# A change to a kernel

A Trainium2 kernel in raw Bass. Each change is traced through the code before it is run; then its result is given, and at the end why.

## The inputs

From the reference program:

~~~python
D_MODEL = 1024
BATCH = 1
SEQ = 512
DEPTH = 2
EPS = 1e-6
ROPE_THETA = 10000.0
NEG = -1e30
TINY = 1e-30
Q_BLOCK = 128
NSA_HEADS = 8
NSA_KV_GROUPS = 2
NSA_HEAD_DIM = 64
CMP_BLOCK = 32
CMP_STRIDE = 16
CMP_HIDDEN = 4 * NSA_HEAD_DIM
SLC_BLOCK = 64
SLC_TOPK = 16
N_LOCAL_FORCED = 2
FORCE_BONUS = 1e4
SLC_Q_BLOCK = 64
WINDOW = 512
MLA_HEADS = 8
MLA_Q_LORA = 256
MLA_KV_LORA = 128
MLA_NOPE = 64
MLA_ROPE = 32
MLA_V = 64
D_FF = 4 * D_MODEL
NSA_Q_COLS = NSA_HEADS * NSA_HEAD_DIM
NSA_KV_COLS = 2 * NSA_KV_GROUPS * NSA_HEAD_DIM
NSA_GATE_COLS = 3 * NSA_HEADS
IN_SPLITS = (NSA_Q_COLS, NSA_KV_COLS, NSA_KV_COLS, NSA_KV_COLS, NSA_GATE_COLS,
             MLA_Q_LORA, MLA_KV_LORA, MLA_ROPE, D_MODEL, D_MODEL)
IN_COLS = sum(IN_SPLITS)
kernel_name = 'hybrid_nsa_mla_gated_block'
_gather_bg = jax.vmap(jax.vmap(lambda t, i: t[i]))
_drawn_inputs = setup_inputs
def setup_inputs(seed: int = 0) -> dict:
    key = jax.random.key(seed)
    ks = jax.random.split(key, 20)
    L = DEPTH
    hd = NSA_HEAD_DIM
    def nrm(k, shape, scale):
        return jax.random.normal(k, shape, jnp.float32) * scale
    def gain(k, shape):
        return 1.0 + nrm(k, shape, 0.02)
    return {
        'x': nrm(ks[0], (BATCH, SEQ, D_MODEL), 1.0),
        'attn_norm': gain(ks[1], (L, D_MODEL)),
        'w_in': nrm(ks[2], (L, D_MODEL, IN_COLS), D_MODEL ** -0.5),
        'cmp_pe': nrm(ks[3], (L, 2, CMP_BLOCK, hd), 0.1),
        'cmp_w1': nrm(ks[4], (L, 2, CMP_BLOCK * hd, CMP_HIDDEN), (CMP_BLOCK * hd) ** -0.5),
        'cmp_w2': nrm(ks[5], (L, 2, CMP_HIDDEN, hd), CMP_HIDDEN ** -0.5),
        'nsa_w_o': nrm(ks[6], (L, NSA_Q_COLS, D_MODEL), NSA_Q_COLS ** -0.5),
        'mla_q_norm': gain(ks[7], (L, MLA_Q_LORA)),
        'mla_kv_norm': gain(ks[8], (L, MLA_KV_LORA)),
        'mla_w_uq': nrm(ks[9], (L, MLA_Q_LORA, MLA_HEADS * (MLA_NOPE + MLA_ROPE)), MLA_Q_LORA ** -0.5),
        'mla_w_ukv': nrm(ks[10], (L, MLA_KV_LORA, MLA_HEADS * (MLA_NOPE + MLA_V)), MLA_KV_LORA ** -0.5),
        'mla_w_o': nrm(ks[11], (L, MLA_HEADS * MLA_V, D_MODEL), (MLA_HEADS * MLA_V) ** -0.5),
        'w_out': nrm(ks[12], (L, D_MODEL, D_MODEL), D_MODEL ** -0.5),
        'mlp_norm': gain(ks[13], (L, D_MODEL)),
        'w_up': nrm(ks[14], (L, D_MODEL, D_FF), D_MODEL ** -0.5),
        'w_down': nrm(ks[15], (L, D_FF, D_MODEL), D_FF ** -0.5),
        'final_norm': gain(ks[16], (D_MODEL,)),
    }
def setup_inputs(seed=0):
    import zlib
    import numpy as np
    out = dict(_drawn_inputs(seed))
    spreads = {}
    factors = {'attn_norm': 8.0,
     'cmp_pe': 2.711,
     'mla_q_norm': 8.0,
     'mla_kv_norm': 8.0,
     'final_norm': 2.846}
    for name, (base, spread) in spreads.items():
        noise = np.random.default_rng([zlib.crc32(name.encode()), seed]).standard_normal(out[name].shape)
        drawn = base * np.exp(spread * noise) if base else spread * noise
        out[name] = jnp.asarray(drawn.astype(out[name].dtype))
    for name, factor in factors.items():
        out[name] = (out[name] * factor).astype(out[name].dtype)
    return out
~~~

## The kernel

This version passes the check below. Parts that the changes do not touch are left out, as marked.

~~~python
from contextlib import ExitStack
import concourse.bass as bass
from concourse import mybir
F32 = mybir.dt.float32
R32 = mybir.dt.float32r
BF16 = mybir.dt.bfloat16
ACT = mybir.ActivationFunctionType
ALU = mybir.AluOpType
AX = mybir.AxisListType
P = 128
L = 2
S = 512
D = 1024
KT = D // P
QT = S // P
HD = 64
HEADS = 8
PAIRS = HEADS // 2
N_CMP = (S - 32) // 16 + 1
NC = 32
EPS = 1e-6
TINY = 1e-30
NSA_SCALE = HD ** -0.5
MLA_SCALE = 96 ** -0.5
# ... lines 25 to 31 stand in the diff
UNITS = PREFIX + DURING + LATE
UNIT = {item: u for u, item in enumerate(UNITS)}
U_WB = len(UNITS)
U_OUT = U_WB + KT // 2
U_MLP = U_OUT + KT
QUARTERS = 4
U_QUARTER = 2 * KT
NU = U_MLP + QUARTERS * U_QUARTER
SMALL_UNITS = ("W1", "W2K", "W2V")
SMALL = [u for u, item in enumerate(UNITS) if item[0] in SMALL_UNITS]
BIG = [u for u in range(NU) if u not in SMALL]
SN = {u: n for n, u in enumerate(SMALL)}
BN = {u: b for b, u in enumerate(BIG)}
NS, NB = len(SMALL), len(BIG)
BN.update({NU + b: NB + b for b in range(2)})
SMALL_AT = {("Q", 1): [0], ("CQ", 1): [1], ("CQ", 2): [2], ("Q", 2): [3], ("MISC", 0): [4], ("Q", 3): [5], ("GATE", 0): [6],
            ("GATE", 1): [7], ("GATE", 2): [8], ("GATE", 3): [9]}
def earlier(u):
    if u in SN:
        return SMALL[SN[u] - 2] if SN[u] >= 2 else -1
    return BIG[BN[u] - 2] if BN[u] >= 2 else BN[u] - 2
WUSED0 = 2
NSA_JOBS = [(t, e, br, qt) for t in range(PAIRS) for e in range(2) for br in range(2) for qt in reversed(range(QT))]
MLA_JOBS = [(t, e, 0, qt) for t in range(PAIRS) for e in range(2) for qt in reversed(range(QT))]
JOBS = NSA_JOBS + MLA_JOBS
NJ, NSA_NJ = len(JOBS), len(NSA_JOBS)
NHP = NJ // QT
NHEAD = 2 * HEADS
PT_STEP = 384
PT_LEN = 3 * PT_STEP + S
LAG_SUM, LAG_T, LAG_SPLIT, LAG_PV, LAG_O = 2, 3, 4, 6, 7
STEPS = NJ + LAG_O + 2
# ... lines 64 to 68 left out
for n in range(len(DURING) * PIECES):
    at = max(n - 1, 0) if n < PIECES else n - 1 + n // PIECES if n < 3 * PIECES else 14 + (n - 3 * PIECES) * 6 // 5
    FILL[at].append((DURING[n // PIECES], n % PIECES))
for item, steps in ((("MLA", 1), (65, 66, 67, 71)), (("MLA", 2), (73, 74, 75, 78)), (("WA", 0), (76, 77, 79, 80)),
                    (("MLA", 3), (81, 82, 83, 86)), (("WA", 1), (84, 85, 87, 88)), (("WA", 2), (90, 91, 93, 94)),
                    (("WA", 3), (96, 97, 98, 99))):
    for piece, i in enumerate(steps):
        FILL[i].append((item, piece))
# ... lines 77 to 85 stand in the diff
        return [("MQ", i, 0), ("MQ", i, 1), ("MK", i, 0), ("MV", i, 0)][piece]
    if name == "WA":
        return ("A", 2 * i + piece // 2)
    return item
def ends(item, piece):
    return not (item[0] == "GATE" and piece < PIECES - 1 or item[0] == "WA" and piece % 2 == 0)
FIRST_TILES = [("KC", 0), ("VC", 0), ("KS", 0), ("KW", 0), ("Q", 0), ("CQ", 0), ("Q", 1), ("CQ", 1), ("CQ", 2), ("Q", 2),
               ("CM", 0), ("MISC", 0), ("CB", 0), ("CB", 1), ("GT", 0), ("Q", 3), ("HT", 0), ("GATE", 0), ("GATE", 1),
               ("W2K", 0), ("GATE", 2), ("CS", 0), ("GATE", 3), ("CS", 1), ("GATE", 4), ("HT", 1), ("W2V", 0)]
# ... lines 95 to 99 left out
NG = G_MLP + QUARTERS * U_QUARTER
# ... lines 101 to 106 left out
for t in (("HT", 1), ("W2V", 0), ("WT", 0), ("WT", 1)):
    BANK[t] = 5
shared = [t for _, t in ENDED if t[0] != "WT"]
for n, t in enumerate(shared):
    BANK[t] = (n + 1 + BANK["GATE", FIRST_GATE - 1]) % 2
LAST_BANKS = [0, 1, 4, 5]
BANKS = [BANK[t] for t in TILES] + [LAST_BANKS[n % 4] for n in range(NG - G_OUT)]
BEFORE = [max([h for h in range(g) if BANKS[h] == BANKS[g]],
              default=max([-len(LAST_BANKS)] + [h - NG for h in range(NG) if BANKS[h] == BANKS[g]])) for g in range(NG)]
# ... lines 116 to 147 left out
def build(nc, units, units_n, params, x_in, tables, cf32, cmasks, gates_dram, out):
    ctx = ExitStack()
    with ctx:
# ... lines 151 to 159 left out
        xg = sb("xg", [P, 2, KT, S], R32)
# ... lines 161 to 171 left out
        F = sb("F", [P, 8, S], F32)
# ... lines 173 to 197 left out
        H = area[:, 0:8192].rearrange("p (c m n) -> p c m n", c=2, m=KT)
# ... lines 199 to 234 left out
        def split_done(eng, l, u, f=0):
            if u in SN:
                eng.wait_ge(s_wlon[SN[u] % 2], l * (NS // 2) + (SN[u] // 2 + 1))
            else:
                eng.wait_ge(s_wlo[BN[u] % 2], l * (NB // 2) + f * KT + (BN[u] // 2 + 1))
        def g_tile(t):
            return PS[BANK[t]]
        def last_tile(n):
            return PS[LAST_BANKS[n % 4]]
        def b_tile(m):
            return (SB + TP)[m % 4]
# ... lines 246 to 253 left out
        def closes(j):
            t, e, br, qt = JOBS[j]
            if qt > 0 or (j < NSA_NJ and br == 0):
                return None
            return (0 if j < NSA_NJ else HEADS) + 2 * t + e
# ... lines 259 to 271 left out
        s_wused = sem("s_wused")
        s_first = sem("s_first")
        s_gfree = sem("s_gfree")
# ... lines 275 to 299 left out
        s_ohi, s_ofree, s_olo = sems("s_ohi", "s_ofree", "s_olo")
        s_mready, s_mhi, s_mlo = sems("s_mready", "s_mhi", "s_mlo")
        s_mab, s_mg, s_mghi, s_mglo = sems("s_mab", "s_mg", "s_mghi", "s_mglo")
# ... lines 303 to 309 left out
        def _(sp):
# ... lines 311 to 318 left out
            with sp.Fori(0, L) as l:
                for u in range(U_MLP):
                    if u == U_OUT:
                        sp.wait_ge(s_wused, l * NU + (U_OUT + WUSED0))
# ... lines 323 to 343 left out
        def _(pool):
# ... lines 345 to 351 left out
            with pool.Fori(0, L) as l:
# ... lines 353 to 360 left out
                def scale(j):
                    pool.wait_ge(s_rsum, l * (NJ // 2) + (j // 2 + 1))
# ... lines 363 to 365 left out
                    pool.tensor_scalar(p, p, rsum[:, j % 8:j % 8 + 1], gt[:, qt, col:col + 1] if j < NSA_NJ else 1.0,
                                       ALU.mult, ALU.mult).then_inc(s_scl, 1)
                def split_lo(u):
                    split_rounded(pool, l, u)
                    pool.tensor_tensor(wslot(u)[:, 1, :], staged(u), wslot(u)[:, 0, :], ALU.subtract)\
                        .then_inc(s_wlo[BN[u] % 2], 1)
# ... lines 372 to 375 left out
                def output_rest(n, scaled):
                    half_ = slice(64 * (n % 2), 64 * (n % 2) + 64)
                    pool.wait_ge(s_scl, l * NJ + scaled)
                    pool.wait_ge(s_ofree, l * NHEAD + (n + 1))
                    pool.tensor_tensor(o_place(n, 1), F[half_, 5 + 2 * (n % 2), :], F[half_, 4 + 2 * (n % 2), :], ALU.add)\
                        .then_inc(s_olo, 1)
                    pool.wait_ge(s_olo, l * NHEAD + (n + 1))
                def mla_key_rest(p):
                    u = max(v for v in SPLIT_STEP if SPLIT_STEP[v] <= FIRST_STEP["MLA", p])
                    split_done(pool, l, u)
                    pool.wait_ge(s_mhi, l * NMHI + (MHI["PE", p] + 1))
                    pool.tensor_tensor(MK[64:128, p % 2, :, 1, :], kpe[64:128, :].unsqueeze(1).broadcast_to([64, 2, S]),
                                       MK[64:128, p % 2, :, 0, :], ALU.subtract).then_inc(s_mlo, 1)
                    pool.wait_ge(s_mlo, l * NMLO + (MLO["PE", p] + 1))
                def mla_query_rest(p, e):
                    pool.wait_ge(s_mhi, l * NMHI + (MHI["MQ", p, e] + 1))
                    pool.tensor_tensor(MQ[:, p % 2, e, 1, :], E[:, e, :], MQ[:, p % 2, e, 0, :], ALU.subtract)\
                        .then_inc(s_mlo, 1)
                def load_gate(m):
# ... lines 395 to 397 left out
                    else:
                        pool.wait_ge(s_gfree, l * NG + (TILE["A", m - 2] + 1 + GFREE0))
                    pool.sem_inc(s_stand, 1)
                    pool.dma_start(E[:, 2 + m % 2, :], gates_dram[m]).then_inc(s_ald[m % 2], 16)
                for br in range(2):
                    key_rest(br)
                for i in range(FIRST_GATE):
                    store_gate(i)
                for i in range(STEPS):
# ... lines 407 to 418 stand in the diff
                    for m in range(KT):
                        if EMPTY["A", m] == i + 4:
                            load_gate(m)
                    for t in EMPTY_AT[i - 2]:
                        if t[0] == "GATE":
                            store_gate(t[1])
                        if t[0] == "MQ":
# ... lines 426 to 438 stand in the diff
                        if m >= 2:
                            pool.wait_ge(s_hlo, l * (QUARTERS * KT) + f * KT + (m - 1))
                        pool.tensor_tensor(F[:, m % 2, :], Y[:, m % 2, :], Y[:, m % 2, :], ALU.mult)\
                            .then_inc(s_hsq, 1)
        @block.scalar
        def _(act):
            def split_hi(l, u, f=0):
                split_begins(act, l, u, f)
                act.activation(wslot(u)[:, 0, :], staged(u), ACT.Copy).then_inc(s_whin if u in SN else s_whi, 1)
            def square(n, m, x_ready, gain):
                act.wait_ge(s_gfree, x_ready)
# ... lines 450 to 452 left out
                act.activation(xg[:, 0, m, :], x[:, m, :], ACT.Copy, scale=gain).then_inc(s_xhi, 1)
            def root(n):
                act.wait_ge(s_ms, n + 1)
                act.activation(rc[:, 1, :], SB[1][:, 0:QT], ACT.Sqrt, scale=1.0 / D, bias=eps).then_inc(s_rms, 1)
            def spread(n):
                act.wait_ge(s_spread, n + 1)
                act.activation(rs[:, :], SB[0][:, :], ACT.Copy).then_inc(s_rs, 1)
# ... lines 460 to 462 left out
            split_hi(0, 0)
# ... lines 464 to 468 left out
            with act.Fori(0, L) as l:
                def emptied(t):
                    act.wait_ge(s_gfree, l * NG + (TILE[t] + 1 + GFREE0))
# ... lines 472 to 479 left out
                def q_hi(t):
# ... lines 481 to 483 left out
                    act.activation(QS[64:128, 2 * t + 1, :], q[64:128], ACT.Copy, scale=NSA_SCALE).then_inc(s_rhi, 1)
# ... lines 485 to 491 left out
                def v_hi():
                    act.wait_ge(s_rs, l * 2 + 1)
                    act.wait_ge(s_wused, l * NU + (UNIT["V", 1] + 1 + WUSED0))
# ... lines 495 to 515 left out
                def nsa_gates():
                    act.wait_ge(s_tgT, l + 1)
                    act.activation(gt[:, :, :], g_tile(("GT", 0))[:, 0:QT * 24].rearrange("p (q n) -> p q n", q=QT),
                                   ACT.Tanh, scale=0.5).then_inc(s_tg, 1)
                def swap_key():
                    act.wait_ge(s_pe1, l + 1)
                    act.activation(F[64:96, 6, :], kpe[96:128, :], ACT.Copy)
                    act.activation(F[96:128, 6, :], kpe[64:96, :], ACT.Copy).then_inc(s_swap, 1)
# ... lines 524 to 526 left out
                def c_root():
                    act.wait_ge(s_cms, l + 1)
                    for kind in range(2):
                        ins = act.activation(crc[:, 1, kind, :], g_tile(("CM", 0))[:, QT * kind:QT * kind + QT], ACT.Sqrt,
                                             scale=1.0 / (128 if kind else 256), bias=eps)
                    ins.then_inc(s_crms, 1)
                def c_hi(c):
                    act.wait_ge(s_cf, l * 3 + (c + 1))
                    act.activation(cn[:, 0, c, :], E[:, c, :], ACT.Copy).then_inc(s_chi, 1)
                def hidden_copy(kind):
                    act.wait_ge(s_wused, l * NU + (UNIT["W1", 4 * kind + 3] + 1 + WUSED0))
                    act.activation(F[0:64, 6, 256 * kind:256 * kind + 256], O[kind][64:128, 0:256], ACT.Copy)\
                        .then_inc(s_hcp, 1)
                def hidden_tanh(kind):
                    cols = slice(256 * kind, 256 * kind + 256)
                    act.wait_ge(s_hsum, l * 2 + (kind + 1))
                    act.activation(F[0:64, 6, cols], F[0:64, 7, cols], ACT.Tanh, scale=0.5).then_inc(s_ht, 1)
                def hidden_hi(kind):
# ... lines 545 to 549 left out
                    else:
                        dst = HV[:, 0, :, :, :].rearrange("p j g (r n) -> p (j g) r n", n=NC)
                        src = hT.rearrange("p (a n) -> p a n", n=NC).unsqueeze(2).broadcast_to([P, 4, 4, NC])
                        act.activation(dst, src, ACT.Copy, scale=0.5).then_inc(s_hThi, 1)
                def kc_hi():
                    act.wait_ge(s_wused, l * NU + (UNIT["W2K", 0] + 1 + WUSED0))
                    act.activation(kcmp[:, 0, :], g_tile(("W2K", 0))[:, 0:64], ACT.Copy).then_inc(s_kchi, 1)
                def vc_hi():
                    act.wait_ge(s_wused, l * NU + (UNIT["W2V", 0] + 1 + WUSED0))
                    for b in range(4):
                        rows = slice(32 * b, 32 * b + 32)
                        src = g_tile(("W2V", 0))[rows, 0:2 * HD].rearrange("p (g n) -> p g n", g=2)
# ... lines 562 to 567 left out
                def compressed_hi(gr):
                    act.wait_ge(s_cT, l * 2 + (gr + 1))
                    act.activation(pcT[:, gr, 0, :], g_tile(("WT", gr))[:, :], ACT.Copy).then_inc(s_cThi, 1)
                def probs_hi(j):
                    hp, qt = j // QT, JOBS[j][3]
                    act.wait_ge(s_trans, l * NJ + (j + 1))
                    if hp >= 2:
                        act.wait_ge(s_pv, l * NHP + (hp - 1))
                    act.activation(pt_view(hp % 2, 0, qt), tp_view(j % 2, qt), ACT.Copy).then_inc(s_phi, 1)
                def exps(i):
                    w = (JOBS[i][3] + 1) * P
                    act.wait_ge(s_max, l * NJ + (i + 1))
                    act.activation(prob(i, w), SB[i % 2][:, 0:w], ACT.Exp, bias=nmx[:, i % 4:i % 4 + 1],
                                   accum_out=sums[:, i % 4:i % 4 + 1]).then_inc(s_exp, 1)
                def output_hi(j, n):
                    half_ = slice(64 * (n % 2), 64 * (n % 2) + 64)
                    act.wait_ge(s_pv, l * NHP + (j // QT + 1))
                    if n >= 2:
                        act.wait_ge(s_olo, l * NHEAD + (n - 1))
                    if n == 6:
                        act.wait_ge(s_wused, l * NU + (UNIT["GATE", NGATE - 1] + 1 + WUSED0))
                    act.activation(F[half_, 4 + 2 * (n % 2), :], O[n % 2][64:128, :], ACT.Copy)
                    act.activation(o_place(n, 0), O[n % 2][0:64, :], ACT.Copy).then_inc(s_ohi, 1)
                def gate_tanh(i):
                    emptied(("GATE", i))
                    act.activation(Y[:, i % 2, :], Y[:, i % 2, :], ACT.Tanh, scale=0.5).then_inc(s_ty, 1)
                def mla_begin(p):
                    act.wait_ge(s_scores, l * NJ + QK_AFTER[p])
# ... lines 596 to 599 left out
                def mla_q(p, e):
                    emptied(("MQ", p, e))
                    act.activation(MQ[:, p % 2, e, 0, :], E[:, e, :], ACT.Copy).then_inc(s_mhi, 1)
# ... lines 603 to 607 left out
                def mla_v(p):
                    act.wait_ge(s_pv, l * NHP + V_AFTER[p])
                    act.wait_ge(s_wused, l * NU + (UNIT["MLA", p] + 1 + WUSED0))
# ... lines 611 to 664 left out
                for i in range(STEPS):
# ... lines 666 to 682 left out
                    for t in EMPTY_AT[i - 1]:
                        if t[0] == "GATE":
# ... lines 685 to 687 left out
                    j = i - LAG_O
                    if 0 <= j < NJ and closes(j) is not None:
                        output_hi(j, closes(j))
                    for u in SPLIT_STEP:
                        if SPLIT_STEP[u] == i:
                            split_hi(l, u)
                    for p in range(PAIRS):
                        if FIRST_STEP["MLA", p] == i:
                            mla_begin(p)
# ... lines 697 to 726 stand in the diff
        def _(dve):
            chain = Chain(dve, s_dvec)
            def split_lo(l, u, f=0):
                split_rounded(dve, l, u, f)
                dve.tensor_tensor(wslot(u)[:, 1, :], staged(u), wslot(u)[:, 0, :], ALU.subtract)\
                    .then_inc(s_wlon[SN[u] % 2] if u in SN else s_wlo[BN[u] % 2], 1)
            def rest(out_ap, full, scale, hi):
                return dve.scalar_tensor_tensor(out_ap, full, scale, hi, ALU.mult, ALU.subtract)
            def norm_sum(n, m, gain):
# ... lines 736 to 738 left out
                else:
                    dve.wait_ge(s_sqadd, n * KT + m)
                    dve.tensor_tensor(F[:, 2, :], F[:, 2, :], F[:, m % 2, :], ALU.add).then_inc(s_sqadd, 1)
                dve.wait_ge(s_xhi, n * KT + (m + 1))
                rest(xg[:, 1, m, :], x[:, m, :], gain, xg[:, 0, m, :]).then_inc(s_xlo, 1)
            def norm_diagonals(n):
# ... lines 745 to 748 left out
                dve.tensor_tensor(F[:, 3, :].rearrange("p (q n) -> p q n", q=QT), ident.unsqueeze(1).broadcast_to([P, QT, P]),
                                  rc[:, 0, :].unsqueeze(2).broadcast_to([P, QT, P]), ALU.mult).then_inc(s_diag, 1)
            dve.sem_inc(s_gfree, GFREE0)
# ... lines 752 to 760 left out
            with dve.Fori(0, L) as l:
                def evac(tile, unit, dst):
                    dve.wait_ge(s_wused, l * NU + (UNIT[unit] + 1 + WUSED0))
                    dve.tensor_tensor(dst, g_tile(tile)[:, :], rs[:, :], ALU.mult).then_inc(s_gfree, 1)
                def own(item):
                    dve.wait_ge(s_gfree, l * NG + (TILE[item] + 1 + GFREE0))
                def q_lo(t):
# ... lines 768 to 770 left out
                    rest(QS[0:64, 2 * t + 1, :], q[64:128], NSA_SCALE, QS[64:128, 2 * t + 1, :]).then_inc(s_rlo, 1)
                def cosines(r):
                    dve.wait_ge(s_wused, l * NU + (UNIT[ROPED[r]] + 1 + WUSED0))
# ... lines 774 to 776 left out
                    dve.tensor_tensor(F[:, 2 + r % 2, :], g_tile(ROPED[r])[:, :], cosR, ALU.mult).then_inc(s_cosd, 1)
                def rotated(r):
                    dve.wait_ge(s_rot, l * 7 + (r + 1))
                    dve.tensor_tensor(F[:, r % 2, :], F[:, r % 2, :], sinR, ALU.mult).then_inc(s_gfree, 1)
# ... lines 781 to 787 left out
                    dve.tensor_tensor(F[:, 4 + r % 2, :], F[:, 2 + r % 2, :], F[:, r % 2, :], ALU.add).then_inc(s_roped, 1)
# ... lines 789 to 813 left out
                def key_products():
                    own(("MISC", 0))
                    dve.tensor_tensor(kpe[64:128, :], E[64:128, 5, :], tabM[64:128, :], ALU.mult).then_inc(s_pe1, 1)
                def key_sum():
                    dve.wait_ge(s_swap, l + 1)
                    dve.tensor_tensor(kpe[64:128, :], kpe[64:128, :], F[64:128, 6, :], ALU.add).then_inc(s_kpe, 1)
                def nsa_gates():
                    dve.wait_ge(s_tg, l + 1)
                    dve.tensor_scalar(gt[:, :, :], gt[:, :, :], 0.5, 0.5, ALU.mult, ALU.add).then_inc(s_gfree, 1)
                def c_diagonals():
# ... lines 824 to 826 left out
                    dve.sem_inc(s_gfree, 1)
# ... lines 828 to 832 left out
                def c_norm(c):
                    dve.wait_ge(s_cspread, l * 2 + (c // 2 + 1))
                    gain = par[:, PR_QN + c:PR_QN + c + 1]
                    dve.scalar_tensor_tensor(E[:, c, :], E[:, c, :], gain, g_tile(("CB", c // 2))[:, :],
                                             ALU.mult, ALU.mult).then_inc(s_cf, 1)
                    if c > 0:
                        dve.wait_ge(s_cf, l * 3 + (c + 1))
                        dve.sem_inc(s_gfree, 1)
                def c_lo(c):
                    dve.wait_ge(s_chi, l * 3 + (c + 1))
                    dve.tensor_tensor(cn[:, 1, c, :], E[:, c, :], cn[:, 0, c, :], ALU.subtract).then_inc(s_clo, 1)
                def hidden_sum(kind):
                    cols = slice(256 * kind, 256 * kind + 256)
                    dve.wait_ge(s_hcp, l * 2 + (kind + 1))
                    dve.tensor_tensor(F[0:64, 7, cols], O[kind][0:64, 0:256], F[0:64, 6, cols], ALU.add).then_inc(s_hsum, 1)
# ... lines 848 to 852 left out
                def hidden_lo(kind):
# ... lines 854 to 863 left out
                    ins.then_inc(s_gfree, 1)
                def kc_lo():
                    dve.wait_ge(s_kchi, l * 2 + 1)
                    dve.tensor_tensor(kcmp[:, 1, :], g_tile(("W2K", 0))[:, 0:64], kcmp[:, 0, :], ALU.subtract)\
                        .then_inc(s_gfree, 1)
                def vc_lo():
                    dve.wait_ge(s_kchi, l * 2 + 2)
                    for b in range(4):
                        rows = slice(32 * b, 32 * b + 32)
                        src = g_tile(("W2V", 0))[rows, 0:2 * HD].rearrange("p (g n) -> p g n", g=2)
# ... lines 874 to 926 left out
                def output_lo(n):
                    half_ = slice(64 * (n % 2), 64 * (n % 2) + 64)
                    dve.wait_ge(s_ohi, l * NHEAD + (n + 1))
                    dve.tensor_tensor(F[half_, 5 + 2 * (n % 2), :], O[n % 2][0:64, :], o_place(n, 0), ALU.subtract)\
                        .then_inc(s_ofree, 1)
                def mla_rotate(p, e):
# ... lines 933 to 935 left out
                    dve.tensor_tensor(E[:, e, :], g_tile(("MQ", p, e))[:, :], tabM, ALU.mult).then_inc(s_gfree, 1)
                def gated_half(m):
                    if m % 2 == 0:
                        dve.wait_ge(s_first, l * 8 + (m // 2 + 1))
                    else:
                        dve.wait_ge(s_wused, l * NU + (UNIT["WA", m // 2] + 1 + WUSED0))
# ... lines 942 to 950 left out
                    dve.scalar_tensor_tensor(half_out[m], E[:, 2 + m % 2, :], 1.0, g_tile(("A", m))[:, :], ALU.add,
                                             ALU.mult).then_inc(s_gfree, 1)
                def mla_k(p):
# ... lines 954 to 957 left out
                    ins.then_inc(s_gfree, 1)
                def mla_v(p):
# ... lines 960 to 962 left out
                    dve.tensor_tensor(both[:, :, HD:P], src, both[:, :, 0:HD], ALU.subtract).then_inc(s_gfree, 1)
# ... lines 964 to 971 left out
                for u, item in enumerate(PREFIX):
                    name, i = item
                    if u == 0:
# ... lines 975 to 977 left out
                        dve.tensor_tensor(sinR, sinN, rs[:, :], ALU.mult).then_inc(s_tab, 1)
# ... lines 979 to 1037 left out
                for i in range(STEPS):
                    if i < NJ:
                        max_of(i)
                    if i % 2 == 0 and 0 <= i - LAG_SUM < NJ:
                        sums_of(i - LAG_SUM)
                    if 0 <= i - LAG_SPLIT < NJ:
# ... lines 1044 to 1048 left out
                    for t in EMPTY_AT[i]:
# ... lines 1050 to 1052 left out
                        if name == "GATE":
# ... lines 1054 to 1059 left out
                        if name == "MV":
                            mla_v(t[1])
                        if name == "A":
                            gated_half(t[1])
                    j = i - LAG_O
                    if 0 <= j < NJ and closes(j) is not None:
                        output_lo(closes(j))
                    if 2 <= i < 8:
# ... lines 1068 to 1112 stand in the diff
                        down(f, k)
                    up(f + 1)
# ... lines 1115 to 1121 stand in the diff
                dve.scalar_tensor_tensor(final[m], x[:, m, :], par_all[:, L * NPAR + m:L * NPAR + m + 1], rs[:, :],
                                         ALU.mult, ALU.mult).then_inc(s_fin, 1)
        @block.tensor
        def _(pe):
            def three(dst, a, b, first, last):
                pe.matmul(dst, a(0), b(0), start=first, stop=False)
                pe.matmul(dst, a(0), b(1), start=False, stop=False)
                return pe.matmul(dst, a(1), b(0), start=False, stop=last)
            def wtile(u, k, width=P):
                return lambda c: wslot(u)[:, c, k * width:(k + 1) * width]
            def rows(t, k):
                return lambda c: t[:, c, k, :]
            def tile(dst, u, t, first=None):
                for k in range(KT):
                    if first is not None:
                        first(k)
                    ins = three(dst, wtile(u, k), rows(t, k), k == 0, k == KT - 1)
                ins.then_inc(s_wused, 1)
# ... lines 1140 to 1147 left out
            pe.sem_inc(s_wused, WUSED0)
            with pe.Fori(0, L) as l:
                def unit(u):
                    split_done(pe, l, u)
                def free(t):
                    pe.wait_ge(s_gfree, l * NG + (BEFORE[TILE[t]] + 1 + GFREE0))
                def emptied(t):
                    pe.wait_ge(s_gfree, l * NG + (TILE[t] + 1 + GFREE0))
# ... lines 1156 to 1159 left out
                def values_of(hf):
# ... lines 1161 to 1172 left out
                    ins.then_inc(s_wused, 1)
# ... lines 1174 to 1181 left out
                def hidden(i):
# ... lines 1183 to 1191 left out
                    ins.then_inc(s_wused, 1)
# ... lines 1193 to 1200 left out
                def compressed_keys():
# ... lines 1202 to 1205 left out
                        ins = three(g_tile(("W2K", 0))[:, 0:64], wtile(UNIT["W2K", 0], c), lambda b: HK[:, b, c, :],
                                    c == 0, c == 1)
                    ins.then_inc(s_wused, 1)
                def compressed_values():
# ... lines 1210 to 1214 left out
                            ins = three(g_tile(("W2V", 0))[:, 64 * gr:64 * gr + 64], lambda b: HV[:, b, c, gr, :],
                                        wtile(UNIT["W2V", 0], c, 64), c == 0, c == 1)
                    ins.then_inc(s_wused, 1)
# ... lines 1218 to 1258 left out
                def gate(i, piece):
                    u, dst = UNIT["GATE", i], g_tile(("GATE", i))[:, :]
# ... lines 1261 to 1265 left out
                    if piece == PIECES - 1:
                        ins.then_inc(s_wused, 1)
                def mla(p, piece):
# ... lines 1269 to 1278 left out
                    elif piece == 2:
                        three(dst[:, :], wtile(u, 4), rows(cn, 2), True, True).then_inc(s_mready, 1)
                    else:
# ... lines 1282 to 1284 left out
                        ins.then_inc(s_wused, 1)
# ... lines 1286 to 1318 left out
                def scores(i):
# ... lines 1320 to 1322 left out
                    if i >= 2:
                        pe.wait_ge(s_exp, l * NJ + (i - 1))
# ... lines 1325 to 1335 left out
                def turn(j):
                    pe.wait_ge(s_scl, l * NJ + (j + 1))
                    if j >= 2:
                        pe.wait_ge(s_plo, l * NJ + (j - 1))
                    else:
                        pe.wait_ge(s_gfree, l * NG + (LAST_T[j] + 1 + GFREE0))
# ... lines 1342 to 1344 left out
                def values(j):
# ... lines 1346 to 1350 left out
                    pe.wait_ge(s_plo, l * NJ + (j + 1))
                    if opens and n == 1:
                        emptied(("WT", 1))
                    if opens and n >= 2:
                        pe.wait_ge(s_ofree, l * NHEAD + (n - 1))
# ... lines 1356 to 1370 left out
                def nsa_half(i, piece):
                    u, m = UNIT["WA", i], 2 * i + piece // 2
                    if piece == 0:
                        unit(u)
                        pe.wait_ge(s_olo, l * NHEAD + HEADS)
                    if piece % 2 == 0:
                        free(("A", m))
                    for k in (2 * (piece % 2), 2 * (piece % 2) + 1):
                        ins = three(g_tile(("A", m))[:, :], wtile(u, 4 * (m % 2) + k), rows(on if k < 3 else xg, k),
                                    k == 0, k == 3)
                    if piece % 2 == 1:
                        ins.then_inc(s_first if m % 2 == 0 else s_wused, 1)
                def between(item, piece):
                    name, i = item
                    if name == "GATE":
# ... lines 1386 to 1395 left out
                for i in range(STEPS):
                    if i < NJ:
                        scores(i)
                    if 0 <= i - LAG_PV < NJ:
                        values(i - LAG_PV)
                    if 0 <= i - LAG_T < NJ:
                        turn(i - LAG_T)
                    if i == 0:
                        hidden_T(1)
                    if i == 2:
# ... lines 1406 to 1421 stand in the diff
                    tile(last_tile(m)[:, :], U_OUT + m, H,
                         (lambda k: pe.wait_ge(s_mglo, l * KT + (k + 1))) if m == 0 else None)
                def up(f):
                    for m in range(KT):
                        u = U_MLP + m
                        split_done(pe, l, u, f)
                        pe.wait_ge(s_gfree, l * NG + f * U_QUARTER + (G_MLP + m + 1 + GFREE0 - 4))
                        before = None
                        if isinstance(f, int) and m == 0:
                            before = lambda k: pe.wait_ge(s_xlo, l * 16 + (8 + k + 1))
                        if isinstance(f, int) and m == 1:
                            before = lambda k: spread(l * 2 + 1) if k == 5 else None
                        tile(last_tile(m)[:, :], u, xg, before)
                        if isinstance(f, int) and m == 0:
                            mean_square(l * 2 + 1)
                def down(f):
                    for m in range(KT):
                        u = U_MLP + KT + m
                        split_done(pe, l, u, f)
                        pe.wait_ge(s_gfree, l * NG + f * U_QUARTER + (G_MLP + KT + m + 1 + GFREE0 - 4))
                        tile(last_tile(m)[:, :], u, H,
# ... lines 1443 to 1541 left out
    ins = {k: nc.dram_tensor(k, v.shape, mb.dt.from_np(v.dtype), kind="ExternalInput").ap() for k, v in arrays.items()}
# ... lines 1543 to 1547 left out
~~~

## The check

Each version is built for the chip and then run in the instruction-level simulator with its race detector on. The run must end, and the outputs must be finite and agree with the reference within bounds. A version can fail by a data race, a semaphore race, a deadlock, NaN or inf, wrong values, a read of memory that it has not written, or a refusal by the build. The simulator fills memory that was never written with NaN and refuses most reads of bytes that still belong to an earlier tile.

## Change 1, to the kernel above

~~~diff
--- before.py
+++ after.py
@@ -25,7 +25,7 @@
 NGATE = 2 * KT
 PREFIX = [("KC", 0), ("VC", 0), ("KS", 0), ("V", 0), ("KW", 0), ("V", 1), ("Q", 0), ("CQ", 0), ("Q", 1), ("CQ", 1),
           ("W1", 0), ("CQ", 2), ("W1", 1), ("Q", 2), ("W1", 2), ("MISC", 0), ("W1", 3), ("Q", 3), ("W1", 4), ("GATE", 0),
-          ("W1", 5), ("GATE", 1), ("W2K", 0), ("GATE", 2), ("W1", 6), ("GATE", 3), ("W1", 7), ("GATE", 4), ("W2V", 0)]
+          ("GATE", 1), ("W1", 5), ("W2K", 0), ("GATE", 2), ("W1", 6), ("GATE", 3), ("W1", 7), ("GATE", 4), ("W2V", 0)]
 FIRST_GATE, EARLY = 5, 12
 DURING = [("GATE", i) for i in range(FIRST_GATE, EARLY)] + [("MLA", 0)] + [("GATE", i) for i in range(EARLY, NGATE)]
 LATE = [("MLA", 1), ("MLA", 2), ("WA", 0), ("MLA", 3), ("WA", 1), ("WA", 2), ("WA", 3)]
@@ -77,9 +77,9 @@
 FIRST_STEP = {item: min(i for i in FILL if (item, 0) in FILL[i]) for item in DURING + LATE}
 LAST_STEP = {item: max(i for i in FILL if any(item == x for x, _ in FILL[i])) for item in DURING + LATE}
 SPLIT_STEP = {}
-for u in range(UNIT[DURING[0]] + 1, U_WB + 1):
-    SPLIT_STEP[u] = max(FIRST_STEP[UNITS[u - 1]],
-                        max([LAST_STEP.get(UNITS[v], -1) + 1 for v in BIG if v < u and (u - v) % 2 == 0], default=0))
+for u in range(UNIT[DURING[0]] + 1, U_WB + 2):
+    SPLIT_STEP[u] = max(FIRST_STEP[UNITS[u - 1]] if u <= U_WB else 0,
+                        max([LAST_STEP.get(UNITS[v], -1) + 1 for v in BIG if v < min(u, U_WB) and (u - v) % 2 == 0], default=0))
 def tile_of(item, piece):
     name, i = item
     if name == "MLA":
@@ -407,12 +407,15 @@
                     if i % 2 == 0 and 0 <= i - LAG_SUM < NJ:
                         scale(i - LAG_SUM)
                         scale(i - LAG_SUM + 1)
-                    j = i - LAG_O - 2
-                    if 0 <= j < NJ and closes(j) is not None:
-                        output_rest(closes(j), min(i - LAG_SUM + 2, NJ))
                     for u in SPLIT_STEP:
                         if SPLIT_STEP[u] == i - 1:
                             split_lo(u)
+                    j = i - LAG_O - 2
+                    if 0 <= j < NJ and closes(j) is not None:
+                        done = [u for u in SPLIT_STEP if SPLIT_STEP[u] < i]
+                        if done:
+                            split_done(pool, l, max(done))
+                        output_rest(closes(j), min(i - LAG_SUM + 2, NJ))
                     for p in range(2):
                         if FIRST_STEP["MLA", p] == i - 1:
                             mla_key_rest(p)
@@ -426,13 +429,22 @@
                             mla_query_rest(t[1], t[2])
                 for y in range(2):
                     pool.wait_ge(s_gst[y], (l + 1) * (16 * KT))
-                for m in range(KT):
+                def load_late_gate(m):
                     if m < 4:
                         pool.wait_ge(s_plo, l * NJ + NJ)
                     else:
                         pool.wait_ge(s_mab, l * KT + (m - 3))
                     pool.sem_inc(s_stand, 1)
                     pool.dma_start(F[:, m % 4, :], gates_dram[KT + m]).then_inc(s_gld[m % 4], 16)
+                for m in range(4):
+                    load_late_gate(m)
+                for m in range(KT):
+                    if m < 4:
+                        load_late_gate(m + 4)
+                    pool.wait_ge(s_mghi, l * KT + (m + 1))
+                    if m >= 1:
+                        pool.wait_ge(s_mglo, l * KT + m)
+                    pool.tensor_tensor(H[:, 1, m, :], F[:, 6 + m % 2, :], H[:, 0, m, :], ALU.subtract).then_inc(s_mglo, 1)
                 with pool.Fori(0, QUARTERS) as f:
                     for m in range(KT):
                         pool.wait_ge(s_gfree, l * NG + f * U_QUARTER + (G_MLP + m + 1 + GFREE0))
@@ -697,30 +709,30 @@
                     if 10 <= i < 13:
                         c_hi(i - 10)
                 for m in range(KT):
-                    if m % 2 == 0:
-                        split_hi(l, U_WB + m // 2 + 1)
+                    if m % 2 == 1:
+                        split_hi(l, U_WB + m // 2 + 2)
                     act.wait_ge(s_mg, l * KT + (m + 1))
-                    act.activation(H[:, 0, m, :], F[:, 6 + m % 2, :], ACT.Copy, scale=0.5).then_inc(s_mghi, 1)
+                    act.activation(H[:, 0, m, :], F[:, 6 + m % 2, :], ACT.Copy).then_inc(s_mghi, 1)
                 for m in range(KT):
-                    split_hi(l, U_OUT + m + 1)
+                    split_hi(l, U_OUT + m + 2)
                     square(l * 2 + 1, m, l * NG + (G_OUT + m + 1 + GFREE0), par[:, PR_MLP + m:PR_MLP + m + 1])
                 def up(f):
                     for m in range(KT):
-                        split_hi(l, U_MLP + m + 1, f)
                         if isinstance(f, int) and m == 0:
                             root(l * 2 + 1)
+                        split_hi(l, U_MLP + m + 2, f)
+                        if isinstance(f, int) and m == 0:
                             spread(l * 2 + 1)
                         act.wait_ge(s_gfree, l * NG + f * U_QUARTER + (G_MLP + m + 1 + GFREE0))
                         act.activation(H[:, 0, m, :], Y[:, m % 2, :], ACT.Square).then_inc(s_hhi, 1)
                 up(0)
                 with act.Fori(0, QUARTERS - 1) as f:
                     for m in range(KT):
-                        split_hi(l, U_MLP + KT + m + 1, f)
+                        split_hi(l, U_MLP + KT + m + 2, f)
                     up(f + 1)
                 for m in range(KT):
-                    split_hi(l, NU - KT + m + 1)
+                    split_hi(l, NU - KT + m + 2)
                     square(l * 2 + 2, m, (l + 1) * NG + (GFREE0 - KT + m + 1), nextgain[:, m:m + 1])
-                split_hi(l, NU + 1)
             root(L * 2)
             spread(L * 2)
         @block.vector
@@ -1068,45 +1080,45 @@
                         compressed_weights((i - 2) // 3, (i - 2) % 3)
                     if 11 <= i < 14:
                         c_lo(i - 11)
-                def merged_lo(m):
-                    dve.wait_ge(s_mghi, l * KT + (m + 1))
-                    rest(H[:, 1, m, :], F[:, 6 + m % 2, :], 0.5, H[:, 0, m, :]).then_inc(s_mglo, 1)
                 for m in range(KT):
                     if m % 2 == 0:
-                        split_lo(l, U_WB + m // 2 + 1)
                         dve.wait_ge(s_first, l * 8 + (4 + m // 2 + 1))
                     else:
                         dve.wait_ge(s_wused, l * NU + (U_WB + m // 2 + 1 + WUSED0))
                     dve.wait_ge(s_gld[m % 4], l * 32 + 16 * (m // 4 + 1))
                     dve.scalar_tensor_tensor(F[:, 4 + m % 2, :], F[:, m % 4, :], 1.0, b_tile(m)[:, :], ALU.add, ALU.mult)\
                         .then_inc(s_mab, 1)
-                    if m > 0:
-                        merged_lo(m - 1)
+                    if m % 2 == 1:
+                        split_lo(l, U_WB + m // 2 + 2)
                     dve.wait_ge(s_mab, l * KT + (m + 1))
                     own(("A", m))
+                    if m >= 2:
+                        dve.wait_ge(s_mglo, l * KT + (m - 1))
                     dve.tensor_tensor(F[:, 6 + m % 2, :], F[:, 4 + m % 2, :], half_out[m], ALU.add).then_inc(s_mg, 1)
-                merged_lo(KT - 1)
                 for m in range(KT):
-                    split_lo(l, U_OUT + m + 1)
                     dve.wait_ge(s_wused, l * NU + (U_OUT + m + 1 + WUSED0))
-                    dve.tensor_tensor(x[:, m, :], x[:, m, :], last_tile(m)[:, :], ALU.add).then_inc(s_gfree, 1)
+                    dve.scalar_tensor_tensor(x[:, m, :], last_tile(m)[:, :], 0.5, x[:, m, :], ALU.mult, ALU.add)\
+                        .then_inc(s_gfree, 1)
+                    split_lo(l, U_OUT + m + 2)
                     norm_sum(l * 2 + 1, m, par[:, PR_MLP + m:PR_MLP + m + 1])
                 def up(f):
                     for m in range(KT):
-                        split_lo(l, U_MLP + m + 1, f)
                         if isinstance(f, int) and m == 0:
                             norm_diagonals(l * 2 + 1)
+                            split_lo(l, U_MLP + m + 2, f)
                             dve.wait_ge(s_rs, l * 2 + 2)
                         dve.wait_ge(s_wused, l * NU + f * U_QUARTER + (U_MLP + m + 1 + WUSED0))
                         dve.scalar_tensor_tensor(Y[:, m % 2, :], last_tile(m)[:, :], 0.0, rs[:, :], ALU.max, ALU.mult)\
                             .then_inc(s_gfree, 1)
+                        if not (isinstance(f, int) and m == 0):
+                            split_lo(l, U_MLP + m + 2, f)
                         dve.wait_ge(s_hhi, l * (QUARTERS * KT) + f * KT + (m + 1))
                         dve.wait_ge(s_hsq, l * (QUARTERS * KT) + f * KT + (m + 1))
                         dve.tensor_tensor(H[:, 1, m, :], F[:, m % 2, :], H[:, 0, m, :], ALU.subtract).then_inc(s_hlo, 1)
                 def down(f, k):
-                    split_lo(l, U_MLP + KT + k + 1, f)
                     dve.wait_ge(s_wused, l * NU + f * U_QUARTER + (U_MLP + KT + k + 1 + WUSED0))
                     dve.tensor_tensor(x[:, k, :], x[:, k, :], last_tile(k)[:, :], ALU.add).then_inc(s_gfree, 1)
+                    split_lo(l, U_MLP + KT + k + 2, f)
                 up(0)
                 with dve.Fori(0, QUARTERS - 1) as f:
                     for k in range(KT):
@@ -1115,7 +1127,6 @@
                 for k in range(KT):
                     down(QUARTERS - 1, k)
                     norm_sum(l * 2 + 2, k, nextgain[:, k:k + 1])
-                split_lo(l, NU + 1)
             norm_diagonals(L * 2)
             dve.wait_ge(s_rs, L * 2 + 1)
             for m in range(KT):
@@ -1406,16 +1417,24 @@
                         compressed_values()
                     for piece in FILL[i]:
                         between(*piece)
+                def mla_half(m, ks):
+                    for k in ks:
+                        ins = three(b_tile(m)[:, :], wtile(U_WB + m // 2, 4 * (m % 2) + k), rows(xg, 4 + k), k == 0, k == 3)
+                    if k == 3:
+                        ins.then_inc(s_first if m % 2 == 0 else s_wused, 1)
+                unit(U_WB)
+                pe.wait_ge(s_olo, l * NHEAD + (NHEAD - 2))
+                for m in range(2):
+                    mla_half(m, range(3))
                 pe.wait_ge(s_olo, l * NHEAD + NHEAD)
-                for m in range(KT):
-                    u = U_WB + m // 2
+                for m in range(2):
+                    mla_half(m, (3,))
+                for m in range(2, KT):
                     if m % 2 == 0:
-                        unit(u)
+                        unit(U_WB + m // 2)
                     if m >= 4:
                         pe.wait_ge(s_mab, l * KT + (m - 3))
-                    for k in range(4):
-                        ins = three(b_tile(m)[:, :], wtile(u, 4 * (m % 2) + k), rows(xg, 4 + k), k == 0, k == 3)
-                    ins.then_inc(s_first if m % 2 == 0 else s_wused, 1)
+                    mla_half(m, range(4))
                 for m in range(KT):
                     unit(U_OUT + m)
                     pe.wait_ge(s_gfree, l * NG + (BEFORE[G_OUT + m] + 1 + GFREE0))
~~~

### Trace

1. Hunks in order.
   - PREFIX: ("GATE",1) and ("W1",5) trade units 20 and 21.
   - SPLIT_STEP gains U_WB+1.
   - Pool step loop: `split_lo` moves before `output_rest`, with a new `split_done` between (s_wlo, s_olo).
   - Pool tail: gate loads become `load_late_gate`, and the subtraction into `H[:, 1, m, :]` moves from Vector to Pool (s_mghi, s_mglo, F 6/7).
   - Scalar: splits run two units ahead instead of one, and the 0.5 scale of H goes.
   - Vector: same lookahead, `merged_lo` removed, a wait on s_mglo, and 0.5 applied when x is updated.
   - Tensor: the first two output tiles of U_WB start at `NHEAD - 2`, with k=3 held for NHEAD.

2. PREFIX. BIG keeps GATE 0, GATE 1, GATE 2 and SMALL keeps W1 4, W1 5, W2K, so BN, SN and slot parities stay. FIRST_TILES has GATE 0, GATE 1, W2K with no tile for W1 5, so gfree order stays. Scalar and Vector follow SMALL_AT: at ("Q",3) small 5 (now unit 21) splits after GATE 0. Loads go in unit order within BIG and within SMALL. Under two alternating stages for each of BIG and SMALL, unit 21 would need unit 16 split and unit 20 would need unit 17 split; both precede.

3. Does ("GATE", 1): [7] close a cycle? Small 7 is W1 6, and `earlier` names small 5, W1 5, which now follows GATE 1 on TensorE. GATE 1 needs its own split, issued at ("Q",3), and a free bank. In tile order HT 0 and GATE 0 release before GATE 1, so no release of an older tile can be tied to the later W1 5 entry without breaking the counts. W1 5 writes an O bank and needs small 5, split at Q 3. No cycle shows. The prefix loop bodies are left out, so this is the least visible place.

4. SPLIT_STEP. NJ = 64 + 32 = 96 and STEPS = 105. For U_WB: WA 3 begins at 96, WA 2 ends at 94, so step 96. For U_WB+1: v = U_WB-1 is WA 3, last piece 99, so step 100. Scalar splits at 100 and Pool at 101, both inside the loop. `min(u, U_WB)` keeps UNITS in range. Vector's later increments of the same s_wlo parity (U_WB+3) follow TensorE's use of U_WB+1, which follows Pool's increment, so two producers do not compete for one count.

5. Pool order. At i, Pool splits a unit whose hi half Scalar wrote at step i-1, needing TensorE pieces no later than i-2. Could that need the `output_rest` now behind it? TensorE `values` needs s_ofree, from Vector. NSA halves wait for HEADS = 8 at step 76; head 7 closes at j=63, Pool step 72. Last head: j=95, step 104. Scalar's `output_hi(n)` needs head n-2, at least 8 steps older, against a Pool lag of 2. No cycle. The added `split_done` waits on a split already issued by Pool, so it ends.

6. Early TensorE work. `s_olo >= 14` covers heads 0 to 13. MLA heads 8 and 9 feed xg row 4, 10 and 11 row 5, 12 and 13 row 6, as `rows(xg, 4 + k)` with k 0..2 needs; row 7 waits for 16. The exact `o_place` body is left out, but the pairing by half and by WA's k=3 fits. Tiles 0 and 1 are the first of `(SB + TP)`, namely SB. Are scores still being read there? `turn(95)` waited `s_scl` 96, behind the row sums, behind the last exp, behind the maximum. All SB readers are past.

7. Accumulation flags. Tiles 0 and 1 are open together, but in different SB banks, and each starts only at k=0. The Trainium skill's PSUM page makes `first_mm` clear bits of one bank, so neither group loses its bits. `mla_half(m, range(3))` leaves k=2 and signals nothing; `(3,)` signals s_first for m=0 and s_wused for m=1. Vector therefore still starts F 4 and F 6 after every `output_rest` read of F 4..7.

8. The merge. Vector m writes F 6+m%2. For m=2 it waits s_mglo 1, meaning Pool has read F 6, and Pool had waited s_mghi 1, so Scalar has too. At m=7 it waits 6, covering m=5. Pool operands are SBUF F and H, legal. Pool m=0 loads gate 4 after s_mab 1; m=3 loads gate 7 after s_mab 4. Vector's s_mab 4 sits behind only its m=2 wait on s_mglo 1, already delivered by Pool's m=0. No cycle, and each gate slot is read before refill.

9. The wait of SP at U_OUT needs U_WB+3 used. Scalar and Vector now split U_OUT at m=5. TensorE's m=6 and m=7 need s_mab 3 and 4 and the split of U_WB+3, made at m=3. Vector's m=5 split comes after those, so TensorE can finish and the wait of SP passes. U_OUT+1 at m=7 needs U_WB+3 used: same state.

10. Lookahead chain. WB loop: +2, +3, U_OUT, U_OUT+1. Out loop: U_OUT+2 to U_MLP+1. `up`: U_MLP+2 to +9. `down`: +10 to +17, the next quarter's unit 1. The last quarter gives NU-6 to NU+1, replacing the removed explicit NU+1. Every unit is split once on both engines; BN holds NU+1. Each split now waits the use of unit m, which TensorE can reach with splits already made.

11. First up. Scalar: `root`, split U_MLP+2, `spread`. TensorE's unit 0 signals used, then the mean square; unit 1 is already split and contains the PE spread at k=5, which needs diagonals. Vector makes diagonals before `split_lo`, so it does not block. Bank count: four tiles before a release is needed.

12. Values: H is now the full sum, its remainder is F - hi, and x gains 0.5 times the product through `scalar_tensor_tensor(last_tile, 0.5, x, mult, add)`, one PSUM input. The power of two leaves the sum equal. Loaded H regions are written in both halves before TensorE's m=0 waits s_mglo k+1.

13. Weighing. No fault is found in the printed lines. The riskiest new access is Vector's overwrite of F 6/7 against Pool's read, closed by `dve.wait_ge(s_mglo, l * KT + (m - 1))`; the early SB write is closed by the s_scl chain. The residue is the hidden prefix code around GATE 1 and W1 5, where a deadlock would be the likeliest surprise. A pass is forecast.

Verdict before the run: it passes the check (chance of passing: 80 in 100).

### Result

The version passed the check.

## Why change 1 passed

A near version deadlocked:

~~~text
DeadlockException: Deadlock detected!
simulate(): machine quiescent with 43 timeline(s) still parked — deadlock:
  core 0 I-10151: parked on SemWait { wait: SyncWait { sync_type: semaphore, id: 116, ant_name: Some("s_wlo1"), wait_mode: sem_ge_reg, wait_value: None, wait_reg: Some("SP_tmp_483") }, receive_overhead_ns: 0 }
  core 0 I-1497: parked on SemWait { wait: SyncWait { sync_type: semaphore, id: 195, ant_name: Some("s_mab"), wait_mode: sem_ge_reg, wait_value: None, wait_reg: Some("Pool_tmp_1494") }, receive_overhead_ns: 8 }
[cut]
~~~

From that version to this one (the hunks that bear on the fault; 6 others are left out):

~~~diff
--- before.py
+++ after.py
@@ -78,7 +78,7 @@
 LAST_STEP = {item: max(i for i in FILL if any(item == x for x, _ in FILL[i])) for item in DURING + LATE}
 SPLIT_STEP = {}
-for u in range(UNIT[DURING[0]] + 1, U_WB + 1):
-    SPLIT_STEP[u] = max(FIRST_STEP[UNITS[u - 1]],
-                        max([LAST_STEP.get(UNITS[v], -1) + 1 for v in BIG if v < u and (u - v) % 2 == 0], default=0))
+for u in range(UNIT[DURING[0]] + 1, U_WB + 2):
+    SPLIT_STEP[u] = max(FIRST_STEP[UNITS[u - 1]] if u <= U_WB else 0,
+                        max([LAST_STEP.get(UNITS[v], -1) + 1 for v in BIG if v < min(u, U_WB) and (u - v) % 2 == 0], default=0))
 def tile_of(item, piece):
     name, i = item
~~~

The place that could most easily break is the ownership of unit U_WB+1. Scalar and Vector now split `U_WB + m // 2 + 2` at odd m, so their tail begins at U_WB+2. Only `for u in range(UNIT[DURING[0]] + 1, U_WB + 2)` gives U_WB+1 a split: WA 3 ends at step 99, so SPLIT_STEP is 100, Scalar acts at 100 and Pool at 101, below STEPS = 105.

The near version kept the range end `U_WB + 1`. Its tail is not printed, but no hunk named as bearing on the fault changes it, so it must already have had the +2 lookahead. No engine split U_WB+1. U_WB is 48 and ten units are small, so BN[U_WB+1] is 39, odd: the parked s_wlo1. The SP wait is likely the staging of U_WB+3, which needs that split. TensorE's `unit(U_WB + m // 2)` at m = 2 cannot pass, and Vector stops after s_mab 2, so Pool's gate load 6, which waits for s_mab 3, is likely the other parked wait.

The deciding rule comes from the code: each unit needs both halves split before TensorE's `split_done`. The new Pool subtraction is ordered by s_mghi and s_mglo; Vector's `dve.wait_ge(s_mglo, l * KT + (m - 1))` guards F 6 and 7. The other near-version hunks are not needed to explain the message.

On a chip. No chip run of this version is shown, and a pass in the simulator leaves that open.

The trace in hindsight. Steps 4 and 10 decided it. Step 4 gives U_WB+1 step 100, inside the loop, and step 10 lists the tail from "+2" and finds every unit split once. Recounting confirms 96, 100 and 105, the NU-6 to NU+1 range, heads 0 to 13 under `NHEAD - 2`, and s_mab 4 behind Vector's wait for s_mglo 1. 

Steps 2 and 3 rested on left-out prefix loops and on guessed staging waits; the pass settles in the simulator the doubt about GATE 1 and W1 5. Step 6 rested on the unprinted body of `o_place` and the left-out row-sum lines. Step 13 called the F 6/7 overwrite the riskiest access, while the near run broke at the split hand-over that step 4 had closed.

To carry over. When a split lookahead in this kind of kernel moves from one unit ahead to two, list the units split by the earlier loop and by the tail, and check that the unit at the seam, here U_WB+1, is split exactly once on both the high and low side.
